# A change to a kernel

A Trainium2 kernel in raw Bass. Each change is traced through the code before it is run; then its result is given, and at the end why.

## The inputs

From the reference program:

~~~python
D_MODEL = 1024
BATCH = 1
SEQ = 2048
DEPTH = 1
CHUNK = 64
N_META = 16
PREFIX_LEN = 128
HEAD_DIM = 64
A_HEADS = 8
A_KV_HEADS = 2
A_GROUP = A_HEADS // A_KV_HEADS
WINDOW = 128
WINDOW_CHUNKS = WINDOW // CHUNK
B_HEADS = 8
Q_BLOCK = 128
D_MIX = (A_HEADS + B_HEADS) * HEAD_DIM
N_BUCKETS = 32
MAX_DISTANCE = 128
N_GROUPS = 4
EXPERTS_PER_GROUP = 8
N_EXPERTS = N_GROUPS * EXPERTS_PER_GROUP
TOP_K_IN_GROUP = 2
D_EXPERT = 512
MOE_BLOCK = 128
LN_EPS = 1e-5
DN_ALPHA = (2 * DEPTH) ** 0.25
DN_BETA = (8 * DEPTH) ** -0.25
N_IN = 2 * A_HEADS * 0 + A_HEADS * HEAD_DIM + 2 * A_KV_HEADS * HEAD_DIM + 3 * B_HEADS * HEAD_DIM + B_HEADS
kernel_name = "hybrid_swa_sink_fox_hmoe_block"
_drawn_inputs = setup_inputs
def setup_inputs(seed: int = 0) -> dict:
    key = jax.random.key(seed)
    ks = jax.random.split(key, 24)
    f32 = jnp.float32
    def nrm(k, shape, scale):
        return jax.random.normal(k, shape, f32) * scale
    return {
        'x': nrm(ks[0], (BATCH, SEQ, D_MODEL), 1.0),
        'meta': nrm(ks[1], (N_META, D_MODEL), 1.0),
        'ln_in_g': 1.0 + nrm(ks[2], (D_MODEL,), 0.02),
        'ln_in_b': nrm(ks[3], (D_MODEL,), 0.02),
        'rel_bias': nrm(ks[4], (N_BUCKETS, A_HEADS), 0.5),
        'w_in': nrm(ks[5], (DEPTH, D_MODEL, N_IN), D_MODEL ** -0.5),
        'b_f': jnp.linspace(1.0, 6.0, B_HEADS, dtype=f32)[None, :] + nrm(ks[6], (DEPTH, B_HEADS), 0.1),
        'sinks': nrm(ks[7], (DEPTH, A_HEADS), 0.5),
        'w_o': nrm(ks[8], (DEPTH, D_MIX, D_MODEL), D_MIX ** -0.5 * DN_BETA),
        'ln1_g': 1.0 + nrm(ks[9], (DEPTH, D_MODEL), 0.02),
        'ln1_b': nrm(ks[10], (DEPTH, D_MODEL), 0.02),
        'w_rg': nrm(ks[11], (DEPTH, D_MODEL, N_GROUPS), D_MODEL ** -0.5),
        'b_rg': nrm(ks[12], (DEPTH, N_GROUPS), 0.01),
        'w_re': nrm(ks[13], (DEPTH, D_MODEL, N_EXPERTS), D_MODEL ** -0.5),
        'b_re': nrm(ks[14], (DEPTH, N_EXPERTS), 0.01),
        'w_e_gate': nrm(ks[15], (DEPTH, N_EXPERTS, D_MODEL, D_EXPERT), D_MODEL ** -0.5),
        'w_e_up': nrm(ks[16], (DEPTH, N_EXPERTS, D_MODEL, D_EXPERT), D_MODEL ** -0.5),
        'w_e_down': nrm(ks[17], (DEPTH, N_EXPERTS, D_EXPERT, D_MODEL), D_EXPERT ** -0.5 * DN_BETA),
        'ln2_g': 1.0 + nrm(ks[18], (DEPTH, D_MODEL), 0.02),
        'ln2_b': nrm(ks[19], (DEPTH, D_MODEL), 0.02),
    }
def setup_inputs(seed=0):
    import zlib
    import numpy as np
    out = dict(_drawn_inputs(seed))
    spreads = {}
    factors = {'meta': 8.022,
     'sinks': 64.0,
     'b_rg': 7.108,
     'b_re': 19.711,
     'ln2_g': 8.469,
     'ln2_b': 8.271}
    for name, (base, spread) in spreads.items():
        noise = np.random.default_rng([zlib.crc32(name.encode()), seed]).standard_normal(out[name].shape)
        drawn = base * np.exp(spread * noise) if base else spread * noise
        out[name] = __import__('jax').numpy.asarray(drawn.astype(out[name].dtype))
    for name, factor in factors.items():
        out[name] = (out[name] * factor).astype(out[name].dtype)
    return out
~~~

## The kernel

This version passes the check below. Parts that the changes do not touch are left out, as marked.

~~~python
import math
from contextlib import ExitStack
import concourse.bass as bass
from concourse import mybir
ALU = mybir.AluOpType
ACT = mybir.ActivationFunctionType
AX = mybir.AxisListType
F32 = mybir.dt.float32
F32R = mybir.dt.float32r
I32 = mybir.dt.int32
U32 = mybir.dt.uint32
P = 128
D = 1024
KT = D // P
SEQ = 2048
META = 16
TOK = SEQ + META
TILES = SEQ // P
HD = 64
A_HEADS = 8
A_KV = 2
B_HEADS = 8
HEADS = A_HEADS + B_HEADS
CHUNK = 64
N_BUCKETS = 32
# ... lines 26 to 35 left out
SBT = 512
SBS = SEQ // SBT
CHUNKS = (N_IN - B_HEADS) // P
Q_CHUNKS = [0, 1, 2, 3, 6, 7, 8, 9]
K_CHUNKS = [4, 10, 11, 12, 13]
# ... lines 41 to 43 left out
GROUPS = CHUNKS // GROUP_CHUNKS
# ... lines 45 to 52 left out
class Space:
# ... lines 54 to 57 left out
    def sb(self, name, shape, dt=F32):
        return self.ctx.enter_context(self.nc.sbuf_tensor(f"{self.phase}_{name}", shape, dt))
    def ps(self, name, shape, dt=F32):
        return self.ctx.enter_context(self.nc.psum_tensor(f"{self.phase}_{name}", shape, dt))
# ... lines 62 to 76 left out
WINDOW_QUERIES = 3
# ... lines 78 to 82 left out
    for name, rows, shape in (("k_first", P, (A_KV, WINDOW_FIRST)), ("q_raw", P, (WINDOW_QUERIES, A_HEADS, P)),
                              ("v_cur", P, (WINDOW_VALUES, A_KV, HD + 1)),
                              ("v_prev", META + CHUNK, (WINDOW_VALUES, A_KV, HD + 1)),
                              ("bias", P, (A_HEADS, WINDOW_SPAN)), ("bias0", P, (A_HEADS, WINDOW_SPAN)),
                              ("far", P, (A_HEADS,)), ("sink", P, (A_HEADS,))):
# ... lines 88 to 97 left out
def load_window_keys(sp, t, tile, sem):
    width = tile.shape[-1]
    for kv in range(A_KV):
        for half in range(2):
            sp.dma_start(tile[half * HD:half * HD + HD, kv, WINDOW_PAD:width],
                         t["kT"][kv * HD:kv * HD + HD, 0:width - WINDOW_PAD]).then_inc(sem, 16)
def load_window_queries(sp, t, ahead, n):
    q_raw, slot = window_tiles(ahead)["q_raw"], n % WINDOW_QUERIES
    for half in range(2):
# ... lines 107 to 121 left out
    for tensor, col, width, rel in ((win["bias"], META, WINDOW_SPAN - META, META - prev), (win["bias0"], 0, META, -META),
                                    (win["bias0"], prev, P, 0)):
# ... lines 124 to 126 left out
def phase_project(nc, sems, ident, t, gates, ahead):
    with ExitStack() as ctx:
# ... lines 129 to 194 left out
        META_N = 4
        W_PIECES = 4
        QK = len(QK_CHUNKS)
        CHUNK_GROUPS = [(0, 1), (2, 3), (4,), (6, 7), (8, 9), (10, 11), (12, 13)]
        GROUPS = len(CHUNK_GROUPS)
# ... lines 200 to 245 left out
        def _(sp):
            def load_x(n):
                src = t["meta"] if n == META_N else t["x"][0, (n - (n > META_N)) * P:(n - (n > META_N) + 1) * P, :]
                rows = META if n == META_N else P
# ... lines 250 to 283 left out
            for sb in range(SBS):
                for i in range(QK):
                    if sb + 1 < SBS and i in NORM_AT:
                        load_x(tile_n(4 * (sb + 1) + NORM_AT[i]))
                    if starts_group(i):
                        G = group_of(sb, i) + 2
# ... lines 290 to 292 left out
            for i in range(2):
                sp.wait_ge(h_stored[i], 16 * sum(1 for n in range(TILES + 1) if n % 2 == i and n != META_N))
            sp.wait_ge(table_stored, 16)
            load_biases(sp, t, ahead)
            for i in range(3):
                sp.wait_ge(qk_stored[i], 16 * sum(1 for k in range(QK) if qk_slot(0, k) == i))
# ... lines 299 to 309 left out
        def _(pool):
# ... lines 311 to 320 left out
            def store_v(vi):
                T = v_order[vi]
                pool.wait_ge(v_ready, vi + 1)
                rows = (0, META) if T is None else (META + T * P, P)
                pool.dma_start(t["v"][rows[0]:rows[0] + rows[1], :], v_out[0:rows[1], vi % 2, 0:V_COLS]
                               ).then_inc(v_stored[vi % 2], 16)
            def store_chunk(sb, i):
                c, u, slot = QK_CHUNKS[i], ring_of_chunk(sb, i), qk_slot(sb, i)
                if c in Q_CHUNKS:
                    row, first, dst = Q_CHUNKS.index(c) * P, sb * SBT, t["qT"]
                else:
                    row, first, dst = K_CHUNKS.index(c) * P, META + sb * SBT, t["kT"]
                pool.wait_ge(chunk_out, u + 1)
                if sb % 2 == 0:
                    pool.dma_start(dst[row:row + P, first:first + SBT], qk_out[:, slot]).then_inc(qk_stored[slot], 16)
# ... lines 336 to 361 left out
            for i in range(2):
                pool.wait_ge(h_stored[i], 16 * sum(1 for n in range(TILES + 1) if n % 2 == i and n != META_N))
                pool.wait_ge(v_stored[i], 16 * len(v_order[i::2]))
            for i in range(3):
                pool.wait_ge(qk_stored[i], 16 * sum(1 + s % 2 for s in range(SBS) for k in range(QK) if qk_slot(s, k) == i))
# ... lines 367 to 369 left out
        def _(act):
            def norm(n):
                rows, slot = META if n == META_N else P, n % 2
# ... lines 373 to 375 left out
                nc.scalar.activation(junk[0:rows], x, ACT.Copy, scale=-1.0 / D, accum_out=nm).then_inc(averaged, 1)
                act.wait_ge(averaged, n + 1)
                nc.scalar.activation(junk[0:rows], x, ACT.Square, bias=nm,
                                     accum_out=ssq[0:rows, slot:slot + 1]).then_inc(squared, 1)
                act.wait_ge(squared, n + 1)
                nc.scalar.activation(std[0:rows, slot:slot + 1], ssq[0:rows, slot:slot + 1], ACT.Sqrt,
                                     scale=1.0 / D, bias=eps[0:rows, :]).then_inc(rooted, 1)
# ... lines 383 to 393 left out
            def weights_high(G):
                width = len(CHUNK_GROUPS[G % GROUPS]) * P
# ... lines 396 to 435 left out
            for sb in range(SBS):
# ... lines 437 to 439 left out
                for i in range(QK):
# ... lines 441 to 454 left out
                    if ends_group(i):
                        G = group_of(sb, i) + 2
# ... lines 457 to 461 left out
        def _(dve):
            def norm(n):
                rows, slot = META if n == META_N else P, n % 2
                dve.wait_ge(rooted, n + 1)
                nc.vector.reciprocal(rstd[0:rows, slot:slot + 1], std[0:rows, slot:slot + 1]).then_inc(scaled, 1)
# ... lines 467 to 476 left out
            def turn_low(T):
                dve.wait_ge(hT_high, tile_n(T) + 1)
                at = hT_slot(T) * P
                nc.vector.tensor_tensor(hT_lo[:, :, at:at + P], ps_hT[:], hT_hi[:, :, at:at + P].bitcast(F32),
                                        ALU.subtract).then_inc(hT_split, 1)
            def wv_low(piece):
                dve.wait_ge(w_high, piece + 1)
                ks = slice(2 * piece, 2 * piece + 2)
                nc.vector.tensor_tensor(wv_lo[:, ks], w_raw[:, piece % 2, 0:2 * VW].rearrange("p (k n) -> p k n", n=VW),
                                        wv_hi[:, ks].bitcast(F32), ALU.subtract).then_inc(w_split, 1)
            def weights_low(G):
                width = len(CHUNK_GROUPS[G % GROUPS]) * P
                dve.wait_ge(w_high, W_PIECES + G + 1)
                nc.vector.tensor_tensor(w_lo[:, G % 2, :, 0:width],
                                        w_raw[:, G % 2].rearrange("p (k n) -> p k n", n=GW)[:, :, 0:width],
                                        w_hi[:, G % 2, :, 0:width].bitcast(F32), ALU.subtract).then_inc(w_split, 1)
            def v_copy(vi):
                T = v_order[vi]
                rows, slot = META if T is None else P, vi % 2
# ... lines 496 to 502 left out
                nc.vector.tensor_copy(v_out[0:rows, slot, 512:V_COLS], ps_s[slot][0:rows, 0:P]).then_inc(v_ready, 1)
# ... lines 504 to 522 left out
            nc.vector.tensor_tensor(mT[:, :, META:2 * META], ps_hT[:, :, 0:META], mT[:, :, 0:META].bitcast(F32),
                                    ALU.subtract).then_inc(hT_split, 1)
# ... lines 525 to 532 left out
            for sb in range(SBS):
# ... lines 534 to 539 left out
                for i in range(QK):
                    if sb + 1 < SBS and i in NORM_AT:
                        norm(tile_n(4 * (sb + 1) + NORM_AT[i]))
                    if ends_group(i):
                        G = group_of(sb, i) + 2
# ... lines 545 to 554 left out
            for i in range(2):
                dve.wait_ge(h_stored[i], 16 * sum(1 for n in range(TILES + 1) if n % 2 == i and n != META_N))
# ... lines 557 to 563 left out
            for i, (tensor, rows, keys) in enumerate((
# ... lines 565 to 569 left out
                nc.vector.memset(tensor[rows[0]:rows[1], :, keys[0]:keys[1]], NEG).then_inc(masked, 1)
        @block.tensor
        def _(pe):
            def turn(n):
                rows = META if n == META_N else P
                pe.wait_ge(h_ready, n + 1)
                wait(pe, hT_split, n)
                for k in range(KT):
                    last = nc.tensor.transpose(ps_hT[:, k, 0:rows], hrow[0:rows, n % 2, k * P:(k + 1) * P],
                                               ident[0:rows, 0:rows])
                last.then_inc(transposed, 1)
            def value_products(vi, turn_after=None, turned=None):
                T = v_order[vi]
                rows, slot = META if T is None else P, vi % 2
                pe.wait_ge(hT_split, (META_N if T is None else tile_n(T)) + 1)
                wait(pe, v_ready, vi - 1)
                for k in range(KT):
                    if vi == 0 and k % 2 == 0:
                        pe.wait_ge(w_split, k // 2 + 1)
                    if T is None:
                        high, low = mT[:, k, 0:META], mT[:, k, META:2 * META]
                    else:
                        at = hT_slot(T) * P
                        high, low = hT_hi[:, k, at:at + P], hT_lo[:, k, at:at + P]
                    first, last = k == 0, k == KT - 1
# ... lines 595 to 604 left out
            def chunk_products(sb, i):
# ... lines 606 to 610 left out
                if sb == 0 and QK_CHUNKS[i] in K_CHUNKS:
# ... lines 612 to 614 left out
                    for k in range(KT):
                        first, last = k == 0, k == KT - 1
# ... lines 617 to 660 left out
def bucket_runs(lowest, highest):
    half = N_BUCKETS // 2
# ... lines 663 to 676 left out
def raw_head(ahead):
    raw = ahead["raw"]
    return raw[:, 0:TOK], raw[:, TOK:TOK + SEQ], raw[:, TOK + SEQ:RAW].rearrange("p (b d) -> p b d", d=HD)
def load_head(sp, t, ahead, h):
    k_raw, q_raw, v_raw = raw_head(ahead)
    row, first = (A_KV + h) * HD, SBT + META
    for i, cols in enumerate((slice(0, first), slice(first, TOK))):
        for half in range(2):
            sp.dma_start(k_raw[half * HD:half * HD + HD, cols], t["kT"][row:row + HD, cols]).then_inc(ahead["k_in"][i], 16)
    row = (A_HEADS + h) * HD
    for i, cols in enumerate((slice(0, SBT), slice(SBT, SEQ))):
        for half in range(2):
            sp.dma_start(q_raw[half * HD:half * HD + HD, cols], t["qT"][row:row + HD, cols]).then_inc(ahead["q_in"][i], 16)
# ... lines 690 to 692 left out
def phase_window(nc, sems, ident, t, gates, ahead):
    with ExitStack() as ctx:
        m = Space(nc, ctx, "win", sems)
        PREV = META + CHUNK
        SPAN = PREV + P
        PAD = WINDOW_PAD
        QUAD = WINDOW_QUAD
        S_BANKS, T_BANKS = 3, 3
        win = window_tiles(ahead)
        k_raw = m.sb("k_raw", [P, A_KV, PAD + TOK])
        k_first, q_raw, v_prev, v_cur = win["k_first"], win["q_raw"], win["v_prev"], win["v_cur"]
        far, sink, bias, bias0 = win["far"], win["sink"], win["bias"], win["bias0"]
        k_hi = m.sb("k_hi", [P, A_KV, TILES, SPAN], F32R)
        k_lo = m.sb("k_lo", [P, A_KV, TILES, SPAN], F32R)
        q_two = m.sb("q_two", [P, 3, A_HEADS, P], F32R)
# ... lines 708 to 732 left out
        q_split = m.sem("q_split")
        s_done = m.sem("s_done")
        biased = m.sem("biased")
# ... lines 736 to 756 left out
        def windows(kv, quad, tensor):
            tiles = slice(QUAD * quad, QUAD * (quad + 1))
            keys = k_first if quad == 0 else k_raw[:]
            raw = keys[:, kv]
# ... lines 761 to 764 left out
        def _(sp):
            load_window_keys(sp, t, k_raw, k_in[1])
            for n in range(3, TILES):
                sp.wait_ge(q_split, n - 2)
# ... lines 769 to 775 left out
        def _(pool):
            nc.gpsimd.memset(raw_head(ahead)[2][:, TILES], 0.0).then_inc(fox_zeroed, 1)
            def keys_low(quad):
                pool.wait_ge(k_high, 4 * (quad + 1))
                pool.wait_ge(q_split, quad + 1)
                for kv in range(A_KV):
                    for i, ((src, dst), (_, high)) in enumerate(zip(windows(kv, quad, k_lo), windows(kv, quad, k_hi))):
                        pool.wait_ge(k_split, 4 * quad + 2 * kv + i)
                        nc.gpsimd.tensor_tensor(dst, src, high.bitcast(F32), ALU.subtract).then_inc(k_split, 1)
            def queries_low(n):
                pool.wait_ge(q_high, n + 1)
                pool.wait_ge(q_split, n)
                pool.wait_ge(k_split, 4 * min(n, TILES // QUAD))
                nc.gpsimd.tensor_tensor(q_two[HD:P, n % 3], q_raw[HD:P, n % WINDOW_QUERIES], q_two[HD:P, n % 3].bitcast(F32),
                                        ALU.subtract).then_inc(q_split, 1)
# ... lines 791 to 810 left out
        def _(act):
# ... lines 812 to 816 left out
            def queries_high(n):
                act.wait_ge(q_in[n % WINDOW_QUERIES], 32 * (n // WINDOW_QUERIES + 1))
                wait(act, s_done, 4 * (n - 2))
                nc.scalar.activation(q_two[:, n % 3], q_raw[:, n % WINDOW_QUERIES], ACT.Copy).then_inc(q_high, 1)
# ... lines 821 to 869 left out
        def _(dve):
            nc.vector.memset(oT[:], 0.0).then_inc(zeroed, 1)
            def keys_low(quad):
                dve.wait_ge(k_high, 4 * (quad + 1))
                for kv in range(A_KV):
                    for (src, dst), (_, high) in zip(windows(kv, quad, k_lo), windows(kv, quad, k_hi)):
                        nc.vector.tensor_tensor(dst, src, high.bitcast(F32), ALU.subtract).then_inc(k_split, 1)
            def queries_low(n):
                dve.wait_ge(q_high, n + 1)
                nc.vector.tensor_tensor(q_two[HD:P, n % 3], q_raw[HD:P, n % WINDOW_QUERIES], q_two[HD:P, n % 3].bitcast(F32),
                                        ALU.subtract).then_inc(q_split, 1)
            def add_bias(n, pair):
# ... lines 882 to 885 left out
                for j in range(2):
                    h = 2 * pair + j
                    nc.vector.tensor_tensor_reduce(out=s[:, n % 3, h], in0=ps_s[(4 * n + pair) % S_BANKS][:, j, 0:SPAN],
                                                   in1=add[:, h], scale=1.0, scalar=sink[:, h:h + 1], op0=ALU.add,
                                                   op1=ALU.max, accum_out=top[:, n % 3, h:h + 1]).then_inc(biased, 1)
            def maxima(n):
                dve.wait_ge(biased, A_HEADS * (n + 1))
# ... lines 893 to 895 left out
                nc.vector.tensor_tensor(gap[:, n % 3], sink[:], top[:, n % 3], ALU.subtract).then_inc(gapped, 1)
# ... lines 897 to 918 left out
            def body(n):
# ... lines 920 to 944 left out
                if n == 6:
                    dve.wait_ge(fstep, 3)
                    dve.wait_ge(dstep, 2)
                    nc.vector.tensor_tensor(forget[:], fa[:], forget[:], ALU.subtract).then_inc(dstep, 1)
# ... lines 949 to 954 left out
        def _(pe):
            def scores(n, pair):
                if pair == 0:
                    pe.wait_ge(q_split, n + 1)
                    if n % QUAD == 0:
                        pe.wait_ge(k_split, 4 * (n // QUAD + 1))
                wait(pe, biased, 2 * (4 * n + pair - S_BANKS + 1))
                for j in range(2):
                    h = 2 * pair + j
                    kv = h // (A_HEADS // A_KV)
                    out = ps_s[(4 * n + pair) % S_BANKS][:, j, 0:SPAN]
                    nc.tensor.matmul(out, q_two[:, n % 3, h], k_hi[:, kv, n], start=True, stop=False)
                    done = nc.tensor.matmul(out, q_two[:, n % 3, h], k_lo[:, kv, n], start=False, stop=True)
                done.then_inc(s_done, 1)
            def turn(n, i):
# ... lines 970 to 973 left out
                last = place - T_BANKS
                wait(pe, pT_act if last % 2 else pT_dve, last // 2 + 1)
                for j, h in enumerate(range(4 * (i // 2), 4 * (i // 2) + 4)):
                    cols = slice(j * P, (j + 1) * P)
# ... lines 978 to 999 left out
            def body(n):
                if is_tile(n):
                    scores(n, 0)
                if is_tile(n - 3):
                    values(n - 3, 1)
                if is_tile(n):
                    scores(n, 1)
                    scores(n, 2)
# ... lines 1008 to 1012 left out
                if is_tile(n):
                    scores(n, 3)
# ... lines 1015 to 1021 left out
def row_chunks(i):
    keys = P * (i + 1) + META
    widths = [512] * (keys // 512) + [keys % 512]
    if keys % 512 == META and keys > 512:
        widths[-2:] = [512 - P, P + META]
    return [(sum(widths[:c]), width) for c, width in enumerate(widths)]
def row_pieces(i):
    keys = P * (i + 1) + META
    half = keys // 2 // P * P
    return [(0, keys)] if keys <= 8 * P + META else [(0, half), (half, keys - half)]
def w_piece(ahead, k):
    return ahead["raw"][:, k * D:(k + 1) * D] if k < W_AHEAD else ahead["w_rest"][:, k - W_AHEAD]
def phase_forget(nc, sems, ident, t, ahead):
    with ExitStack() as ctx:
        m = Space(nc, ctx, "fox", sems)
        GROUPS4 = TILES // 4
        UNITS = B_HEADS * GROUPS4
        BLOCKS = TILES + 1
        MASK = -2.0 ** 100
        R_BANKS, T_BANKS = 3, 4
        P_SLOTS = 6
        LAG = 4
        PIECES = 4
        FIRST = SBT + META
        units = [(h, g) for h in range(B_HEADS) for g in range(GROUPS4)]
# ... lines 1047 to 1059 stand in the diff
        k_raw, q_raw, v_raw = raw_head(ahead)
        k_hi = m.sb("k_hi", [P, 2, TOK], F32R)
        k_lo = m.sb("k_lo", [P, 2, TOK], F32R)
        q_two = m.sb("q_two", [P, 2, SEQ], F32R)
        v_two = m.sb("v_two", [P, 2, BLOCKS, 2 * HD], F32R)
        ncum = m.sb("ncum", [P, 2, TOK])
        future = m.sb("future", [P, P])
        future_r = m.sb("future_r", [P, P], F32R)
        ident_r = m.sb("ident_r", [P, P], F32R)
# ... lines 1069 to 1078 left out
        ps_r = [m.ps(f"ps_r{i}", [P, 512]) for i in range(R_BANKS)]
# ... lines 1080 to 1091 left out
        q_split = m.sem("q_split")
        v_split = m.sem("v_split")
        rows_done = m.sem("rows_done")
        biased = m.sem("biased")
# ... lines 1096 to 1100 left out
        pv_done = m.sem("pv_done")
        oT_out = m.sem("oT_out")
        o_turned = m.sem("o_turned")
        summed = m.sem("summed")
        inverse = m.sem("inverse")
        folded = m.sem("folded")
        o_ready = m.sem("o_ready")
        o_stored = [m.pool_dma_sem(f"o_stored{i}") for i in range(2)]
# ... lines 1109 to 1114 stand in the diff
            SPREAD = 0.7
# ... lines 1116 to 1127 stand in the diff
                                   for i, r in enumerate(mine)]
                if n < 0:
                    events += [(0.5 + 0.01 * i, "split", (0, what, which)) for i, (what, which) in enumerate(SPLITS)
                               if (what, which) not in (("k", 0), ("q", 0))]
                if n >= 0:
                    now = range(blocks_before[n], blocks_before[n + 1])
                    events += [((i + 0.5) / len(now), "block", k) for i, k in enumerate(now)]
                    head, g = units[n]
                    if g in (1, 2) and head + 1 < B_HEADS:
                        mine = SPLITS[4 * (g - 1):4 + 6 * (g - 1)]
                        events += [((i + 0.5) / len(mine), "split", (head + 1, *one)) for i, one in enumerate(mine)]
                for _, what, which in sorted(events, key=lambda event: event[0]):
                    yield what, which
        ring = []
        for what, which in steps():
            if what == "scores":
                ring.append(("row", which))
            elif what == "block" and which in back_at:
                ring.append(("back", back_at[which]))
        ring.append(("back", UNITS - 1))
        ring_of = {use: place for place, use in enumerate(ring)}
        @block.sync
        def _(sp):
            def load_keys(h, cols, i):
                row = (A_KV + h) * HD
                for half in range(2):
                    sp.dma_start(k_raw[half * HD:half * HD + HD, cols], t["kT"][row:row + HD, cols]).then_inc(k_in[i], 16)
            def load_queries(h, cols, i):
                row = (A_HEADS + h) * HD
                for half in range(2):
                    sp.dma_start(q_raw[half * HD:half * HD + HD, cols], t["qT"][row:row + HD, cols]).then_inc(q_in[i], 16)
            def load_values(h):
                cols = slice((A_KV + h) * HD, (A_KV + h + 1) * HD)
                sp.dma_start(v_raw[:, 0:TILES], t["v"][META:TOK, cols].rearrange("(b p) d -> p b d", p=P)).then_inc(v_in, 16)
                sp.dma_start(v_raw[0:META, TILES], t["v"][0:META, cols]).then_inc(v_in, 16)
            sp.dma_start(ncum[:, 0, 0:FIRST], row_broadcast(t["ncum"][0, 0:FIRST], P)).then_inc(cum_first, 16)
            sp.dma_start(ncum[:, 0, FIRST:TOK], row_broadcast(t["ncum"][0, FIRST:TOK], P)).then_inc(cum_in[0], 16)
            for h in range(1, B_HEADS):
                sp.wait_ge(v_split, 2 * h)
                load_values(h)
# ... lines 1168 to 1181 stand in the diff
            first_rows = units.index((B_HEADS - 1, 0))
            sp.wait_ge(o_stored[first_rows % 2], 16 * (first_rows // 2 + 1))
            sp.dma_start(ahead["o_first"], t["o"][0:P, :]).then_inc(ahead["o_in"], 16)
        @block.gpsimd
        def _(pool):
            nc.gpsimd.memset(future[:], 0.0).then_inc(future_ready, 1)
            pool.wait_ge(future_ready, 1)
            nc.gpsimd.affine_select(out=future[:], in_=future[:], compare_op=ALU.is_ge, fill=MASK, base=0,
                                    pattern=[[-1, P]], channel_multiplier=1).then_inc(future_ready, 1)
            latest = {}
            def split_low(h, what, i):
                u = h % 2
# ... lines 1194 to 1200 stand in the diff
                    nc.gpsimd.tensor_tensor(k_lo[:, u, K_COLS[i]], k_raw[:, K_COLS[i]], k_hi[:, u, K_COLS[i]].bitcast(F32),
# ... lines 1202 to 1210 stand in the diff
                    nc.gpsimd.tensor_tensor(v_two[:, u, V_ROWS[i], HD:2 * HD], v_raw[:, V_ROWS[i]],
                                            v_two[:, u, V_ROWS[i], 0:HD].bitcast(F32), ALU.subtract).then_inc(v_split, 1)
            def store(n):
                h, g = units[n]
                pool.wait_ge(inverse, n + 1)
                pool.wait_ge(folded, n + 1)
                for sem, count in latest.items():
                    pool.wait_ge({"k": k_split, "q": q_split, "v": v_split}[sem], count)
                latest.clear()
# ... lines 1220 to 1222 left out
                cols = slice((A_HEADS + h) * HD, (A_HEADS + h + 1) * HD)
                pool.dma_start(t["o"][g * SBT:(g + 1) * SBT, cols].rearrange("(j p) d -> p j d", p=P), o[:, n % 2]
                               ).then_inc(o_stored[n % 2], 16)
            for what, which in steps():
                if what == "split" and which[0] > 0:
                    split_low(*which)
                elif what == "block" and which in back_at:
                    store(back_at[which])
            store(UNITS - 1)
            for i in range(2):
                pool.wait_ge(o_stored[i], 16 * UNITS // 2)
        @block.scalar
        def _(act):
            def split_high(h, what, i):
                u = h % 2
                if what == "k":
                    act.wait_ge(k_in[min(i, 1)], 32 * (h + 1))
                    if h >= 2:
                        act.wait_ge(rows_done, rows_before[GROUPS4 * (h - 1)])
                    nc.scalar.activation(k_hi[:, u, K_COLS[i]], k_raw[:, K_COLS[i]], ACT.Copy).then_inc(k_high, 1)
                elif what == "q":
                    act.wait_ge(q_in[min(i, 1)], 32 * (h + 1))
                    if h >= 2:
                        act.wait_ge(rows_done, rows_before[GROUPS4 * (h - 1)])
                    nc.scalar.activation(q_two[:, u, Q_COLS[i]], q_raw[:, Q_COLS[i]], ACT.Copy).then_inc(q_high, 1)
# ... lines 1248 to 1252 left out
            def exponential(r):
                n, j, c, key, width = pieces[r]
                g = units[n][1]
                act.wait_ge(maxed, 4 * n + j + 1)
                wait(act, summed, n - GROUPS4 + 1)
                at = row_at[g][j] + key
                here = s[g % 2][:, at:at + width]
                nc.scalar.activation(here, here, ACT.Exp, bias=ntop[:, n % 2, j:j + 1],
                                     accum_out=part[g][:, j, c:c + 1]).then_inc(probs, 1)
            def probabilities_high(k):
                n, b, keys, skip = blocks[k]
                act.wait_ge(p_turned, k + 1)
                wait(act, pv_done, k + 1 - P_SLOTS)
                nc.scalar.activation(p_hi[0:keys, k % P_SLOTS, skip:SBT], ps_t[k % T_BANKS][0:keys, skip:SBT], ACT.Copy
# ... lines 1267 to 1272 left out
            nc.scalar.activation(future_r[:], future[:], ACT.Copy).then_inc(masks_ready, 1)
            nc.scalar.activation(ident_r[:], ident[:], ACT.Copy).then_inc(masks_ready, 1)
# ... lines 1275 to 1277 left out
            for what, which in steps():
                if what == "block":
# ... lines 1280 to 1282 left out
                elif what == "exp":
                    exponential(which)
                elif what == "split":
                    split_high(*which)
            copy_output(UNITS - 1)
        @block.vector
        def _(dve):
            def split_low(h, what, i):
                u = h % 2
                if what == "k":
                    dve.wait_ge(k_high, PIECES * h + i + 1)
                    nc.vector.tensor_tensor(k_lo[:, u, K_COLS[i]], k_raw[:, K_COLS[i]], k_hi[:, u, K_COLS[i]].bitcast(F32),
# ... lines 1295 to 1302 stand in the diff
                                            v_two[:, u, V_ROWS[i], 0:HD].bitcast(F32), ALU.subtract).then_inc(v_split, 1)
            def maxima(r):
                n, j, c, key, width = rows[r]
                h, g = units[n]
                if j == 0 and c == 0:
                    if h == 0 and g == 0:
                        dve.wait_ge(cum_first, 16)
                    elif g == (1 if h == 0 else 0):
                        dve.wait_ge(cum_in[h % 2], 16 * (h // 2 + 1))
                    if n >= 2:
                        dve.wait_ge(p_turned, blocks_before[n - 1])
                dve.wait_ge(rows_done, r + 1)
                at = row_at[g][j] + key
                nc.vector.tensor_tensor_reduce(out=s[g % 2][:, at:at + width], in0=ps_r[ring_of["row", r] % R_BANKS][:, 0:width],
                                               in1=ncum[:, h % 2, key:key + width], scale=1.0, scalar=10 * MASK,
                                               op0=ALU.add, op1=ALU.max, accum_out=mx[g][:, j, c:c + 1]).then_inc(biased, 1)
# ... lines 1319 to 1325 stand in the diff
                dve.wait_ge(p_high, k + 1)
                nc.vector.tensor_tensor(p_lo[0:keys, k % P_SLOTS, skip:SBT], ps_t[k % T_BANKS][0:keys, skip:SBT],
                                        p_hi[0:keys, k % P_SLOTS, skip:SBT].bitcast(F32), ALU.subtract).then_inc(p_split, 1)
            def divide(n):
                g = units[n][1]
                halves = ps_r[ring_of["back", n] % R_BANKS][:].rearrange("p (j i d) -> p j d i", i=2, d=HD)
                dve.wait_ge(probs, pieces_before[n + 1])
                wait(dve, o_ready, n - 1)
                nc.vector.tensor_reduce(total[:, n % 2], part[g][:], AX.X, ALU.add).then_inc(summed, 1)
# ... lines 1335 to 1345 left out
            for what, which in steps():
                if what == "block":
# ... lines 1348 to 1351 left out
                elif what == "scores":
                    maxima(which)
                elif what == "tops":
                    tops(which)
                elif what == "split" and which[0] == 0:
                    split_low(*which)
            probabilities_low(len(blocks) - 1)
            divide(UNITS - 1)
        @block.tensor
        def _(pe):
            def score_bank(use):
                place = ring_of[use]
                if place >= R_BANKS:
# ... lines 1365 to 1386 stand in the diff
                wait(pe, p_split, k + 1 - T_BANKS)
                out = ps_t[k % T_BANKS]
                for j in range(skip // P, 4):
                    if b == TILES:
                        pe.wait_ge(probs, pieces_before[n] + sum(len(row_pieces(4 * g + i)) for i in range(j + 1)))
                    at = row_at[g][j] + (0 if b == TILES else META + b * P)
                    done = nc.tensor.transpose(out[0:keys, j * P:(j + 1) * P], s[g % 2][:, at:at + keys], ident[:])
                done.then_inc(p_turned, 1)
            def values(k):
                n, b, keys, skip = blocks[k]
                h, g = units[n]
# ... lines 1398 to 1402 left out
                nc.tensor.matmul(out, v_two[0:keys, u, b], p_hi[0:keys, slot, skip:SBT], start=b == TILES, stop=False)
                nc.tensor.matmul(out, v_two[0:keys, u, b], p_lo[0:keys, slot, skip:SBT], start=False, stop=b == 4 * g + 3
                                 ).then_inc(pv_done, 1)
            def turn_back(n):
                pe.wait_ge(oT_out, n + 1)
                bank = score_bank(("back", n))
                for j in range(4):
                    done = nc.tensor.transpose(bank[:, j * P:(j + 1) * P], oT[:, n % 2, j * P:(j + 1) * P], ident[:])
# ... lines 1411 to 1413 left out
            for what, which in steps():
                if what == "block":
# ... lines 1416 to 1422 left out
                elif what == "scores":
                    scores(which)
            for k in range(len(blocks) - LAG, len(blocks)):
                values(k)
            turn_back(UNITS - 1)
# ... lines 1428 to 1433 left out
def choose_group(v, then, logits, left_g, route, s, lo, hi):
    G, E, K = N_GROUPS, PER_GROUP, hi - lo
# ... lines 1436 to 1444 left out
    then(v.tensor_scalar(s["hide"][:], s["group"][:], 1.0, -NEG, ALU.subtract, ALU.mult))
# ... lines 1446 to 1462 left out
def phase_mix(nc, sems, ident, t, logits, route, ahead):
    with ExitStack() as ctx:
# ... lines 1465 to 1618 left out
        def _(dve):
            def turned_low(n, slot, use):
                dve.wait_ge(oT_high, n + 1)
                nc.vector.tensor_tensor(oT_lo[:, slot], ps_oT[:], oT_hi[:, slot].bitcast(F32), ALU.subtract).then_inc(oT_split, 1)
# ... lines 1623 to 1645 left out
            for k in range(KT):
# ... lines 1647 to 1649 left out
                nc.vector.tensor_tensor(w_lo[:, k], w_piece(ahead, k), w_hi[:, k].bitcast(F32), ALU.subtract).then_inc(w_split, 1)
# ... lines 1651 to 1737 left out
def phase_route(nc, sems, ident, t, logits, route, fetch):
    with ExitStack() as ctx:
        m = Space(nc, ctx, "route", sems)
        T, G, E, X = TILES, N_GROUPS, PER_GROUP, N_EXPERTS
        left_g = m.sb("left_g", [P, G])
        left_x = m.sb("left_x", [P, X])
        before = m.sb("before", [P, P])
# ... lines 1745 to 1798 left out
        def _(sp):
# ... lines 1800 to 1806 left out
            for half in range(2):
                ks = slice(half * DT // 2, (half + 1) * DT // 2)
                src = t["w_e_down"][0, bass.ds(first, 1)].squeeze(0).rearrange("(k p) n -> p k n", p=P)
                sp.dma_start(fetch["d_raw"][:, ks], src[:, ks]).then_inc(fetch["dn_in"][half], 16)
# ... lines 1811 to 1845 left out
        def _(dve):
# ... lines 1847 to 1853 left out
            def row(ap, n):
# ... lines 1855 to 1861 left out
            v.tensor_tensor(den[:], top[1][:], top[0][:], ALU.subtract).then_inc(to_exp, 1)
            v.tensor_tensor(gcand[:], gl[:], route["top_group"][:].unsqueeze(2).to_broadcast([P, T, G]),
                            ALU.subtract).then_inc(to_exp, 1)
# ... lines 1865 to 1938 left out
def phase_experts(nc, sems, ident, t, route, fetch):
    with ExitStack() as ctx:
# ... lines 1941 to 1950 left out
        still = m.sb("still", [1, 1])
# ... lines 1952 to 2009 left out
        def _(sp):
# ... lines 2011 to 2021 left out
            def fetch_down(b):
                expert, fresh = look_up(b)
                wait(sp, dn_split, DT * b)
                for half in range(2):
                    ks = slice(half * DT // 2, (half + 1) * DT // 2)
                    src = t["w_e_down"][0, bass.ds(expert, 1)].squeeze(0).rearrange("(k p) n -> p k n", p=P)
                    sp.dma_start(d_raw[:, ks], src[:, ks], cond=fresh).then_inc(dn_in[half], 16)
# ... lines 2029 to 2128 left out
        def _(dve):
# ... lines 2130 to 2139 left out
            def gu_lows(b, ks):
                for k in ks:
                    dve.wait_ge(gu_high, KT * b + k + 1)
                    nc.vector.tensor_tensor(w_lo[:, k], w_raw[:, k].rearrange("p j n -> p (j n)"),
                                            w_hi[:, k].bitcast(F32), ALU.subtract).then_inc(gu_split, 1)
# ... lines 2145 to 2304 left out
def hybrid_block_kernel(nc, t):
    with ExitStack() as ctx:
# ... lines 2307 to 2326 left out
            ahead = {"raw": early_raw.sb("raw", [P, RAW]),
                     "k_in": [early_raw.pool_dma_sem(f"k_in{i}") for i in range(2)],
                     "q_in": [early_raw.pool_dma_sem(f"q_in{i}") for i in range(2)],
                     "v_in": early_raw.pool_dma_sem("v_in"),
                     "w_in": [early_raw.pool_dma_sem(f"w_in{k}") for k in range(KT)]}
# ... lines 2332 to 2349 left out
        with ExitStack() as fetched:
            raw = Space(nc, fetched, "fetch", ctx)
# ... lines 2352 to 2373 left out
~~~

## The check

Each version is built for the chip and then run in the instruction-level simulator with its race detector on. The run must end, and the outputs must be finite and agree with the reference within bounds. A version can fail by a data race, a semaphore race, a deadlock, NaN or inf, wrong values, a read of memory that it has not written, or a refusal by the build. The simulator fills memory that was never written with NaN and refuses most reads of bytes that still belong to an earlier tile.

## Change 1, to the kernel above

~~~diff
--- before.py
+++ after.py
@@ -1047,13 +1047,22 @@
         rows, pieces, blocks = [], [], []
         rows_before, pieces_before, blocks_before = [0], [0], [0]
         for n, (h, g) in enumerate(units):
-            rows += [(n, j, c, key, width) for j in range(4) for c, (key, width) in enumerate(row_chunks(4 * g + j))]
+            rows += [(n, j, c, key, width) for even in (0, 2) for c in range(len(row_chunks(4 * g + even + 1)))
+                     for j in (even, even + 1) for key, width in row_chunks(4 * g + j)[c:c + 1]]
             pieces += [(n, j, c, key, width) for j in range(4) for c, (key, width) in enumerate(row_pieces(4 * g + j))]
             blocks.append((n, TILES, META, 0))
             blocks += [(n, b, P, P * max(0, b - 4 * g)) for b in range(4 * g + 4)]
             rows_before.append(len(rows))
             pieces_before.append(len(pieces))
             blocks_before.append(len(blocks))
+        partner = {}
+        for r in range(len(rows) - 1):
+            n, j, c = rows[r][0:3]
+            if j % 2 == 0:
+                assert rows[r + 1][0:3] == (n, j + 1, c)
+                partner[r], partner[r + 1] = r + 1, r
+        rows_to = {(n, j): max(r for r, row in enumerate(rows) if row[0:2] == (n, j)) + 1
+                   for n in range(UNITS) for j in range(4)}
         copy_at = {blocks_before[n + 1] + LAG: n for n in range(UNITS - 1)}
         back_at = {blocks_before[n + 1] + LAG + 1: n for n in range(UNITS - 1)}
         row_at = [[sum(P * (4 * g + i + 1) + META for i in range(j)) for j in range(5)] for g in range(GROUPS4)]
@@ -1109,6 +1118,11 @@
         block = ctx.enter_context(nc.Block())
         K_COLS = [slice(0, FIRST)] + [slice(SBT * i + META, SBT * (i + 1) + META) for i in range(1, PIECES)]
         Q_COLS = [slice(SBT * i, SBT * (i + 1)) for i in range(PIECES)]
+        def low_queries(u, i, odd):
+            half = slice(0, HD) if odd else slice(HD, P)
+            def tiles_of(columns):
+                return columns.rearrange("p (a b n) -> p a b n", b=2, n=P)[:, :, odd]
+            return tiles_of(q_two[half, u, Q_COLS[i]]), tiles_of(q_raw[half, Q_COLS[i]])
         V_ROWS = [slice(0, 8), slice(8, BLOCKS)]
         SPLITS = [("v", 0), ("k", 0), ("q", 0), ("v", 1)] + [(what, i) for i in range(1, PIECES) for what in "kq"]
         def steps():
@@ -1116,12 +1130,11 @@
             for n in range(-1, UNITS):
                 events = []
                 if n + 1 < UNITS:
-                    g = units[n + 1][1]
                     ahead = range(rows_before[n + 1], rows_before[n + 2])
                     rate = SPREAD / len(ahead)
-                    events += [(rate * (i + 0.5), "scores", r) for i, r in enumerate(ahead)]
+                    events += [(rate * (max(r, partner.get(r, r)) - ahead[0] + 0.5), "scores", r) for r in ahead]
                     for j in range(4):
-                        done = sum(len(row_chunks(4 * g + i)) for i in range(j + 1))
+                        done = max(rows_to[n + 1, j], partner.get(rows_to[n + 1, j] - 1, 0) + 1) - rows_before[n + 1]
                         events.append((rate * (done + 0.4), "tops", 4 * (n + 1) + j))
                         mine = [r for r in range(pieces_before[n + 1], pieces_before[n + 2]) if pieces[r][1] == j]
                         events += [(rate * (done + 0.8) + 0.14 * SPREAD * (i + 0.5) / len(mine), "exp", r)
@@ -1168,14 +1181,14 @@
                 sp.wait_ge(k_split, PIECES * h)
                 load_keys(h, slice(0, FIRST), 0)
                 load_keys(h, slice(FIRST, TOK), 1)
-                sp.wait_ge(q_split, PIECES * h)
+                sp.wait_ge(q_split, 2 * PIECES * h)
                 load_queries(h, slice(0, SBT), 0)
                 load_queries(h, slice(SBT, SEQ), 1)
                 if h >= 2:
                     sp.wait_ge(biased, rows_before[GROUPS4 * (h - 1)])
                 sp.dma_start(ncum[:, h % 2], row_broadcast(t["ncum"][h], P)).then_inc(cum_in[h % 2], 16)
             sp.wait_ge(k_split, PIECES * B_HEADS)
-            sp.wait_ge(q_split, PIECES * B_HEADS)
+            sp.wait_ge(q_split, 2 * PIECES * B_HEADS)
             sp.wait_ge(v_split, 2 * B_HEADS)
             for k in range(KT):
                 sp.dma_start(w_piece(ahead, k), t["w_o"][0, k * P:(k + 1) * P, :]).then_inc(ahead["w_in"][k], 16)
@@ -1194,7 +1207,7 @@
                 for sem, count in latest.items():
                     pool.wait_ge({"k": k_split, "q": q_split, "v": v_split}[sem], count)
                 latest.clear()
-                latest[what] = (2 if what == "v" else PIECES) * h + i + 1
+                latest[what] = {"v": 2 * h + i + 1, "k": PIECES * h + i + 1, "q": 2 * (PIECES * h + i + 1)}[what]
                 if what == "k":
                     pool.wait_ge(k_high, PIECES * h + i + 1)
                     pool.wait_ge(k_split, PIECES * h + i)
@@ -1202,9 +1215,10 @@
                                             ALU.subtract).then_inc(k_split, 1)
                 elif what == "q":
                     pool.wait_ge(q_high, PIECES * h + i + 1)
-                    pool.wait_ge(q_split, PIECES * h + i)
-                    nc.gpsimd.tensor_tensor(q_two[HD:P, u, Q_COLS[i]], q_raw[HD:P, Q_COLS[i]],
-                                            q_two[HD:P, u, Q_COLS[i]].bitcast(F32), ALU.subtract).then_inc(q_split, 1)
+                    for odd in range(2):
+                        pool.wait_ge(q_split, 2 * (PIECES * h + i) + odd)
+                        low, raw = low_queries(u, i, odd)
+                        nc.gpsimd.tensor_tensor(low, raw, low.bitcast(F32), ALU.subtract).then_inc(q_split, 1)
                 else:
                     pool.wait_ge(v_high, 2 * h + i + 1)
                     pool.wait_ge(v_split, 2 * h + i)
@@ -1295,8 +1309,9 @@
                                             ALU.subtract).then_inc(k_split, 1)
                 elif what == "q":
                     dve.wait_ge(q_high, PIECES * h + i + 1)
-                    nc.vector.tensor_tensor(q_two[HD:P, u, Q_COLS[i]], q_raw[HD:P, Q_COLS[i]],
-                                            q_two[HD:P, u, Q_COLS[i]].bitcast(F32), ALU.subtract).then_inc(q_split, 1)
+                    for odd in range(2):
+                        low, raw = low_queries(u, i, odd)
+                        nc.vector.tensor_tensor(low, raw, low.bitcast(F32), ALU.subtract).then_inc(q_split, 1)
                 else:
                     dve.wait_ge(v_high, 2 * h + i + 1)
                     nc.vector.tensor_tensor(v_two[:, u, V_ROWS[i], HD:2 * HD], v_raw[:, V_ROWS[i]],
@@ -1319,7 +1334,7 @@
             def tops(which):
                 n, j = which // 4, which % 4
                 g = units[n][1]
-                dve.wait_ge(biased, rows_before[n] + sum(len(row_chunks(4 * g + i)) for i in range(j + 1)))
+                dve.wait_ge(biased, rows_to[n, j])
                 nc.vector.tensor_reduce(ntop[:, n % 2, j:j + 1], mx[g][:, j], AX.X, ALU.max, negate=True).then_inc(maxed, 1)
             def probabilities_low(k):
                 n, b, keys, skip = blocks[k]
@@ -1365,22 +1380,34 @@
                     what, which = ring[place - R_BANKS]
                     pe.wait_ge(biased if what == "row" else folded, which + 1)
                 return ps_r[place % R_BANKS]
-            def scores(r):
+            def score_parts(r):
                 n, j, c, key, width = rows[r]
                 h, g = units[n]
-                i, u = 4 * g + j, h % 2
+                i = 4 * g + j
+                return (ps_r[ring_of["row", r] % R_BANKS], h % 2, slice(i * P, (i + 1) * P), slice(key, key + width), width,
+                        key + width == P * (i + 1) + META)
+            def high_scores(r):
+                n, j, c, key, width = rows[r]
+                h, g = units[n]
                 if j == 0 and c == 0:
                     pe.wait_ge(k_split, PIECES * h + g + 1)
-                    pe.wait_ge(q_split, PIECES * h + g + 1)
-                bank = score_bank(("row", r))
-                out, queries, keys = bank[:, 0:width], slice(i * P, (i + 1) * P), slice(key, key + width)
-                last = key + width == P * (i + 1) + META
-                nc.tensor.matmul(out, q_two[:, u, queries], k_hi[:, u, keys], start=True, stop=False)
-                done = nc.tensor.matmul(out, q_two[:, u, queries], k_lo[:, u, keys], start=False, stop=not last)
+                    pe.wait_ge(q_split, 2 * (PIECES * h + g + 1))
+                score_bank(("row", r))
+                bank, u, queries, keys, width, last = score_parts(r)
+                nc.tensor.matmul(bank[:, 0:width], q_two[:, u, queries], k_hi[:, u, keys], start=True, stop=False)
                 if last:
-                    done = nc.tensor.matmul(bank[:, width - P:width], ident_r[:], future_r[:],
-                                            start=False, stop=True)
-                done.then_inc(rows_done, 1)
+                    nc.tensor.matmul(bank[:, width - P:width], ident_r[:], future_r[:], start=False, stop=False)
+            def low_scores(r, half):
+                bank, u, queries, keys, width, last = score_parts(r)
+                nc.tensor.matmul(bank[:, 0:width], q_two[half, u, queries], k_lo[half, u, keys], start=False, stop=True
+                                 ).then_inc(rows_done, 1)
+            def scores(r):
+                high_scores(r)
+                if r not in partner:
+                    low_scores(r, slice(0, P))
+                elif partner[r] < r:
+                    low_scores(r - 1, slice(0, HD))
+                    low_scores(r, slice(HD, P))
             def turn(k):
                 n, b, keys, skip = blocks[k]
                 g = units[n][1]
~~~

### Trace

1. Hunks in order.
 - `rows` is reordered by pairs of query tiles; `partner` and `rows_to` are new.
 - `low_queries` gives views of `q_two` and `q_raw`, with the half chosen by tile parity.
 - `steps` gets new keys for scores and tops.
 - SP waits on `q_split` double.
 - Pool's `latest` count for "q" doubles, and its q split becomes two instructions.
 - DVE's q split becomes two instructions.
 - `tops` waits for `rows_to[n, j]`.
 - PE splits `scores` into `high_scores` and `low_scores`, the latter on 64 or 128 partitions, over the `ps_r` banks.

2. Row lists. `row_chunks` for i=0,1,2 gives one chunk each, and i=3 (528 keys) gives 384+144. For g=0 the new order of (j,c) is (0,0),(1,0),(2,0),(3,0),(3,1): 5 rows. For g=2 the chunk counts are 3,3,3,4: six rows for j=0,1, then seven for j=2,3. For g=3 the counts are 4,4,4,5: 17 rows. Could an even tile have a chunk that its odd neighbour lacks, tripping the assert? Counts never fall with i, and the c loop follows the odd tile, so every even row is followed by its partner. The unpaired rows are (3, last c). `range(len(rows) - 1)` leaves out only a j=3 row. The assert holds.

3. Event order. Both rows of a pair get the key of the later one: `max(r, partner.get(r, r))`. The sort is stable and scores are put in before every other kind, so a pair stays adjacent in `steps()` and in `ring`. Keys rise with r, so `biased` and `rows_done` still count in row order. PE raises `rows_done` for r-1, then r, in `low_scores`. A trailing unpaired row raises its own.

4. Tops. For g=0, j=0: `rows_to`=1, partner row 1, done=2, key 2.4 rates. The pair's scores stand at 1.5. DVE therefore reaches tops after both maxima and waits `biased` ≥ 1, which covers mx column j=0. For j=1, done=2 as well; the tie leaves j=0 first, so `maxed` 4n+j+1 keeps its meaning. For j=3, done=5. In g=2, the wait for j=0 is row 4+1=5, its last chunk. All chunks of a j lie at or below `rows_to`.

5. Exponentials. Does the tie in done break the counts on `probs`? In g=2, tiles 8 and 9 have two pieces each, both with done=6. The keys are 6.8 rates plus 0.035 and 0.105 of SPREAD for both j. The order becomes j0p0, j1p0, j0p1, j1p1, no longer the order of `pieces`. PE's `turn` waits `pieces_before[n]`+2 for j=0, which now means j0p0 and j1p0. In that block b is TILES, so `at = row_at[g][0]` with 16 keys: inside piece 0, which starts at 0. It is finished. For j=1 the wait of 4 covers all four. In g=3, j=2 has done=16 and j=3 done=17, with rate SPREAD/17: j2 at 17.395 and 18.585 rates, j3 at 18.395 and 19.585. The order is j2p0, j3p0, j2p1, j3p1; the wait of 6 covers j2p0, again the only bytes read. j=3 waits for 8. The later blocks of that unit follow this j=3 wait on the PE queue, so piece 1 is covered. `divide` waits for all pieces. The suspicion closes: only the columns of piece 0 are read under the weaker counts.

6. Query halves. ACT fills both halves of `q_two` with high values. For 512 columns the rearrange gives a=2, b=2, n=128; `[:, :, odd]` takes tiles 4i+odd and 4i+2+odd. Even tiles become low in 64:128, odd tiles low in 0:64. Raw and target have the same partitions, so the SBUF inputs of the DVE instruction start together. The two instructions write different halves and do not overlap. Each reads its own output bytes in place with identical patterns, as the subtraction elementwise requires.

7. `q_split` counts. h=0 on DVE: 2 per piece, 8 in all. Pool h=1, i=0 waits 8, subtracts, waits 9, subtracts: 10. PE for h=1,g=0 waits 2*(4+0+1)=10. Last head: h=7, i=3 waits 62 and 63 and ends at 64; SP's last wait is 64. SP for h=1 waits 8 before reloading `q_raw`. DVE's increments are all met before Pool's first, so the two writers do not mix. `latest` stores the doubled count for "q", e.g. 10. The counts agree.

8. Products. `high_scores` multiplies 128 partitions by `k_hi`, whose halves hold the same keys: (qh+ql)·kh for either parity. `low_scores(r - 1, slice(0, HD))` takes an even tile's high half, `low_scores(r, slice(HD, P))` an odd tile's high half, each with `k_lo`. Only ql·kl is dropped, a product of two rounding errors. Unpaired rows use all 128. The mask matmul now stands before the low product; its 128 columns were written by the start matmul and accumulate. The start clears bits only in its own bank.

9. Row tiles. The two 64-partition matmuls lie in different row groups and can run together. The Trainium skill's PSUM page warns that different row tiles must not write one bank at once. Rows r-1 and r have ring places p and p+1, and R_BANKS is 3, so the banks differ, as [P,512] fp32 fills one bank each. The neighbours, high matmuls before and whatever follows, use other engine rows too, but matmuls start and complete in program order, per the TensorE page. Start partitions 0 and 64 are legal and equal for both operands.

10. Deadlock. `high_scores(r)` waits for ring[p-2] while row r-1 is unfinished. Is ring[p-2] possibly r-1 or something DVE does after it? No: r-1 is at p. If ring[p-2] is a row, its low product was issued, since pairs are adjacent, and DVE's maxima for it comes before maxima(r-1). If it is a back use, it belongs to an earlier step; DVE's exact lines in that block step are left out, but its divide is called for that step's use. No cycle appears in the printed lines.

11. Reuse. ACT's high split for h≥2 waits `rows_done` at `rows_before[4*(h-1)]`, all rows through h-2; its last increment is a low product issued after the highs. `maxima` tests j==0 and c==0, still the first row of each unit, so the `ncum` and `p_turned` waits guard all later rows.

12. Weighing. The riskiest new accesses are the META transposes under the interleaved `probs` counts, closed by piece 0 being first for each j, and the paired row tiles, closed by adjacent ring places in a ring of three. Counts, halves and order all agree. The remaining doubt lies in left-out lines and the builder's handling of the 64-partition fp32r operands. The forecast is a pass.

Verdict before the run: it passes the check (chance of passing: 85 in 100).

### Result

The version passed the check. It also gave the right result on a Trainium2 chip.

## Why change 1 passed

A near version deadlocked:

~~~text
DeadlockException: Deadlock detected!
simulate(): machine quiescent with 38 timeline(s) still parked — deadlock:
  core 0 I-10636: parked on SemWait { wait: SyncWait { sync_type: semaphore, id: 139, ant_name: Some("fox_biased"), wait_mode: sem_ge_imm, wait_value: Some(1), wait_reg: None }, receive_overhead_ns: 29 }
  core 0 I-6088: parked on SemWait { wait: SyncWait { sync_type: semaphore, id: 137, ant_name: Some("fox_v_split"), wait_mode: sem_ge_imm, wait_value: Some(2), wait_reg: None }, receive_overhead_ns: 0 }
[cut]
~~~

From that version to this one:

~~~diff
--- before.py
+++ after.py
@@ -1135,5 +1135,5 @@
                     events += [(rate * (max(r, partner.get(r, r)) - ahead[0] + 0.5), "scores", r) for r in ahead]
                     for j in range(4):
-                        done = rows_to[n + 1, j] - rows_before[n + 1]
+                        done = max(rows_to[n + 1, j], partner.get(rows_to[n + 1, j] - 1, 0) + 1) - rows_before[n + 1]
                         events.append((rate * (done + 0.4), "tops", 4 * (n + 1) + j))
                         mine = [r for r in range(pieces_before[n + 1], pieces_before[n + 2]) if pieces[r][1] == j]
~~~

The easiest place to break is the order that `steps()` gives every compute engine. `scores(r)` now issues no low product for the even row of a pair until its odd partner comes, so both rows carry the later key `rate * (max(r, partner.get(r, r)) - ahead[0] + 0.5)`. The first unit has 5 rows, so the rate is 0.7/5 = 0.14. Rows 0 and 1 both stand at 1.5 rates, 0.21.

The rule is the code's own: each compute engine walks this list in order, and `tops` does `dve.wait_ge(biased, rows_to[n, j])`, which only `maxima` on the same DVE queue can meet. It must therefore come after them.

The near version set `done = rows_to[n + 1, j] - rows_before[n + 1]`, which is 1 for j=0. Its tops then stood at 1.4 rates, 0.196, ahead of `maxima(0)`. DVE would wait for `biased` ≥ 1 with the increment behind it. The message shows I-10636 parked on `fox_biased` with wait value 1. I-6088, on `fox_v_split` with value 2, is likely SP's `sp.wait_ge(v_split, 2 * h)` at h=1: a consequence, since DVE's head 0 v splits stand at 0.5 and 0.53, behind the parked tops.

Taking the maximum with the partner's row plus 1 gives done=2 and a key of 2.4 rates, after both maxima.

The trace in hindsight. The forecast was right. Step 4 decided it: done=2, tops at 2.4 rates against scores at 1.5, exactly the line in which the near version differs. Step 5's piece orders also hold: in the last group j2p0, j3p0, j2p1, j3p1 at 17.395, 18.395, 18.585 and 19.585 rates, with only piece 0 read under the early counts. Step 10 rested partly on the left-out lines of the block step. Step 9 leaned on program order for full-array neighbours, which orders starts and ends but does not exclude overlap. The passing check settles the builder's acceptance of the 64-partition operands; the correct chip run supports step 9 for this case.

To carry over. When work for one item is deferred until its partner's turn in a shared in-order schedule, recompute the sort key of every consumer that waits on the item, and check the first pair: the wait must come after the increments on its own queue.
